# A change to a kernel

A Trainium2 kernel in raw Bass. Each change is traced through the code before it is run; then its result is given, and at the end why.

## The inputs

From the reference program:

~~~python
D_MODEL = 1024
BATCH = 1
SEQ = 256
DEPTH = 2
HEAD_DIM = 64
MOBA_HEADS = 8
SWA_HEADS = 8
SWA_KV_HEADS = 2
MOBA_WIDTH = MOBA_HEADS * HEAD_DIM
SWA_WIDTH = SWA_HEADS * HEAD_DIM
SWA_KV_WIDTH = SWA_KV_HEADS * HEAD_DIM
MIX_WIDTH = MOBA_WIDTH + SWA_WIDTH
IN_WIDTH = 3 * MOBA_WIDTH + SWA_WIDTH + 2 * SWA_KV_WIDTH
MOBA_BLOCK = 256
MOBA_TOPK = 3
MOBA_Q_CHUNK = 32
SWA_WINDOW = 128
D_FF = -(-8 * D_MODEL // (3 * 256)) * 256
ROPE_THETA = 10000.0
EPS = 1e-6
NEG_INF = -1e30
SPLIT_OFFSETS = [MOBA_WIDTH, 2 * MOBA_WIDTH, 3 * MOBA_WIDTH,
                 3 * MOBA_WIDTH + SWA_WIDTH, 3 * MOBA_WIDTH + SWA_WIDTH + SWA_KV_WIDTH]
kernel_name = "hymba_moba_swa_sink_sandwich_trunk"
_drawn_inputs = setup_inputs
def setup_inputs(seed: int = 0) -> dict:
    key = jax.random.key(seed)
    ks = jax.random.split(key, 16)
    f32 = jnp.float32
    def nrm(k, shape, scale):
        return jax.random.normal(k, shape, f32) * scale
    def gain(k, width):
        return 1.0 + 0.05 * jax.random.normal(k, (DEPTH, width), f32)
    return {
        "x": jax.random.normal(ks[0], (BATCH, SEQ, D_MODEL), f32),
        "w_in": nrm(ks[1], (DEPTH, D_MODEL, IN_WIDTH), D_MODEL ** -0.5),
        "b_in": nrm(ks[2], (DEPTH, IN_WIDTH), 0.02),
        "w_out": nrm(ks[3], (DEPTH, MIX_WIDTH, D_MODEL), MIX_WIDTH ** -0.5),
        "g_attn_pre": gain(ks[4], D_MODEL),
        "g_attn_post": gain(ks[5], D_MODEL),
        "g_moba_out": gain(ks[6], MOBA_WIDTH),
        "g_swa_out": gain(ks[7], SWA_WIDTH),
        "attn_sinks": nrm(ks[8], (DEPTH, SWA_HEADS), 0.5),
        "g_ffn_pre": gain(ks[9], D_MODEL),
        "g_ffn_post": gain(ks[10], D_MODEL),
        "w_gate": nrm(ks[11], (DEPTH, D_MODEL, D_FF), D_MODEL ** -0.5),
        "w_up": nrm(ks[12], (DEPTH, D_MODEL, D_FF), D_MODEL ** -0.5),
        "w_down": nrm(ks[13], (DEPTH, D_FF, D_MODEL), D_FF ** -0.5),
    }
def setup_inputs(seed=0):
    import zlib
    import numpy as np
    out = dict(_drawn_inputs(seed))
    spreads = {}
    factors = {'attn_sinks': 3.348}
    for name, (base, spread) in spreads.items():
        noise = np.random.default_rng([zlib.crc32(name.encode()), seed]).standard_normal(out[name].shape)
        drawn = base * np.exp(spread * noise) if base else spread * noise
        out[name] = __import__('jax').numpy.asarray(drawn.astype(out[name].dtype))
    for name, factor in factors.items():
        out[name] = (out[name] * factor).astype(out[name].dtype)
    return out
~~~

## The kernel

This version passes the check below. Parts that the changes do not touch are left out, as marked.

~~~python
from contextlib import ExitStack
import concourse.bass as bass
from concourse import mybir
F32 = mybir.dt.float32
F32R = mybir.dt.float32r
BF16 = mybir.dt.bfloat16
ACT = mybir.ActivationFunctionType
ALU = mybir.AluOpType
AX = mybir.AxisListType
P = 128
D = 1024
T = 2
SEQ = P * T
HEAD = 64
HEADS = 8
GROUP = HEADS * HEAD
KV = 2 * HEAD
IN = 4 * GROUP + 2 * KV
# ... lines 19 to 23 left out
MOBA, SWA = 0, 1
BLOCK = 2048
BLOCKS = [("in", 0, 8, 3 * GROUP + GROUP, 256)]
for col in (3 * GROUP, GROUP, 0, 2 * GROUP):
# ... lines 28 to 37 left out
KF_OWN = 20
BLOCKS += [("down", k, 2, 0, D) for k in range(0, KF, 2)]
NB = len(BLOCKS)
PROJ_COLS = [(4 * GROUP, 256), (3 * GROUP, BANK), (GROUP, BANK), (0, BANK), (2 * GROUP, BANK)]
# ... lines 42 to 47 left out
def before(b, slots=SLOTS):
# ... lines 49 to 55 left out
def completes(b, t):
# ... lines 57 to 61 left out
    if k0 + nk < D // P:
# ... lines 63 to 65 left out
class Order:
    def __init__(self, names):
        self.names = list(names)
        self.at = {n: i for i, n in enumerate(self.names)}
# ... lines 70 to 74 left out
    def before(self, L, name):
        return L * self.n + self.at[name]
    def done(self, L, name):
        return L * self.n + self.at[name] + 1
HOLDS = [[] for _ in range(8)]
for ci in range(5):
    for t in range(T):
        HOLDS[2 - 2 * t + ci % 2].append(("proj", ci, t))
for c in range(2):
    HOLDS[2 + c].append(("out", 0, c))
    HOLDS[c].append(("out", 1, c))
for c in range(FFN_CHUNKS):
    for t in range(T):
        HOLDS[2 - 2 * t].append(("gate", c, t))
        HOLDS[3 - 2 * t].append(("up", c, t))
for c in range(2):
    HOLDS[2 + c].append(("down", 0, c))
    HOLDS[c].append(("down", 1, c))
for j in range(2):
    HOLDS[4 + j].append(("ht", 0, j, 1))
    for g in (SWA, MOBA):
# ... lines 96 to 103 stand in the diff
def trunk(nc, x_in, b_in, g_attn_pre, g_attn_post, g_moba, g_swa, sinks_in,
          g_ffn_pre, g_ffn_post, w_blocks, cos_in, sin_in, xT_first_in, xT_second_in, out):
    depth = b_in.shape[0]
    with ExitStack() as ctx:
        def sb(name, shape, dt=F32):
            return ctx.enter_context(nc.sbuf_tensor(name, shape, dt))
        def sem(name):
            return ctx.enter_context(nc.semaphore(name))
        x = sb("x", [P, T, D])
        actT = {s: sb("actT_" + s, [P, D // P, SEQ], F32R) for s in "hl"}
        fT = {s: sb("fT_" + s, [P, KF_OWN, SEQ], F32R) for s in "hl"}
        raw = sb("raw", [P, RAW, BLOCK])
        w = {s: sb("w_" + s, [P, SLOTS, BLOCK], F32R) for s in "hl"}
        bias = sb("bias", [P, 2, BANK])
        gain_ffn = bias[:].rearrange("p a n -> p (a n)")
        gain_a = sb("gain_a", [P, D])
        gain_b = sb("gain_b", [P, D])
        work = sb("work", [P, 11, BANK])
        stage = work[:, 0, :]
        roped = {(ci, t): work[:, 1 + (T * ci + t - T) % 3, :] for ci in range(1, 4) for t in range(T)}
        probs = work[:, 4:6, :]
        probsT = work[:, 6:8, :]
        o = [work[:, 8 + t, :] for t in range(T)]
        roped.update({(0, t): o[t][:, 0:KV] for t in range(T)})
        rope_tmp = work[:, 10, :]
        y = [work[:, 0:2, :], work[:, 4:6, :]]
        work_row = work[:].rearrange("p a n -> p (a n)")
        xT_row = [work_row[:, 4 * BANK - D // P:4 * BANK + D], work_row[:, 4 * BANK + D:4 * BANK + 2 * D]]
        xT = [work_row[:, 4 * BANK + t * D:4 * BANK + (t + 1) * D].rearrange("p (k n) -> p k n", n=P) for t in range(T)]
        gT = work_row[:, 4 * BANK - D // P:4 * BANK]
        still = work[:, 9, :].bitcast(BF16)
# ... lines 135 to 140 stand in the diff
        kT = {MOBA: sb("kT_0", [P, 4, SEQ]), SWA: sb("kT_1", [P, 1, SEQ])}
        ident = sb("ident", [P, P])
        masks = sb("masks", [P, 4, P], BF16)
        cos = sb("cos", [P, T, HEAD // 2])
        sin = sb("sin", [P, T, HEAD // 2])
        sinks = sb("sinks", [P, 2, 4])
        neg_max = sb("neg_max", [P, 2, T, 2, 4])
        row_sum = sb("row_sum", [P, 2, T, 2, 4])
        top = sb("top", [P, 2, 4])
        sink_exp = sb("sink_exp", [P, 2, 4])
        norms = sb("norms", [P, 16])
        ss_x, rstd_x = norms[:, 0:2], norms[:, 2:4]
        ss_y, rstd_y = norms[:, 4:8].rearrange("p (t c) -> p t c", t=T), norms[:, 8:10]
        ss_o, rstd_o = norms[:, 10:12], norms[:, 12:14]
        constants = sb("constants", [P, 2])
        minus_half, eps = constants[:, 0:1], constants[:, 1:2]
        junk = [[silu[t].bitcast(BF16) for t in range(T)], [rope_tmp.bitcast(BF16)] * T]
        bank = [ctx.enter_context(nc.psum_tensor(f"bank{b}", [P, BANK], F32)) for b in range(8)]
        x_in_done = [sem(f"x_in_done{t}") for t in range(T)]
        xT_in_done = [sem(f"xT_in_done{t}") for t in range(T)]
        still_ready = sem("still_ready")
        part_in = {(b, p): sem(f"part_in{b}_{p}") for b in EARLY for p in range(len(EARLY[b]) - 1)}
        hiT_first = [sem(f"hiT_first{t}") for t in range(T)]
        loT_first = [sem(f"loT_first{t}") for t in range(T)]
# ... lines 165 to 171 left out
        gain_b_in = sem("gain_b_in")
# ... lines 173 to 179 left out
        full = [sem(f"full{b}") for b in range(8)]
        drained = [sem(f"drained{b}") for b in range(8)]
        hiT_ready = sem("hiT_ready")
        x_ready = sem("x_ready")
        rows_ready = sem("rows_ready")
        squares_x = sem("squares_x")
        rstd_x_ready = sem("rstd_x_ready")
        squares_y = sem("squares_y")
        rstd_y_ready = sem("rstd_y_ready")
        rotated = sem("rotated")
        max_ready = sem("max_ready")
        sink_arg_ready = sem("sink_arg_ready")
        sink_exp_ready = sem("sink_exp_ready")
        probsT_used = sem("probsT_used")
        o_ready = sem("o_ready")
        rstd_o_ready = sem("rstd_o_ready")
        o_scaled = sem("o_scaled")
# ... lines 197 to 202 stand in the diff
        pool_step = sem("pool_step")
        dve_step = sem("dve_step")
        HELD = [Order(names) for names in HOLDS]
        RAW_IN = [Order([b for b in range(NB) if slot(b, RAW) == n]) for n in range(RAW)]
        USED = Order([b for b in range(NB) if not completes(b, T - 1)])
        tiles = [(ph, t) for ph in range(2) for t in range(T)]
        X_READY, ROWS, SQ_X, R_X, R_Y = (Order(tiles) for _ in range(5))
        SQ_Y = Order([(ph, t, c) for ph, t in tiles for c in range(2)])
        groups = [(SWA, 0), (SWA, 1), (MOBA, 0), (MOBA, 1)]
        O_READY, R_O, O_SCALED = (Order(groups) for _ in range(3))
        later = [(1, 1), (2, 0), (2, 1), (3, 0), (3, 1)]
        turns = [(0, 0), (1, 0), (0, 1)] + later
        def turned(L, key):
            return len(turns) * L + turns.index(key) + 1
        rounds = [(g, r) for g in (SWA, MOBA) for r in range(3)]
        MAX = Order(rounds)
        PV = Order([(g, r, j) for g, r in rounds for j in range(2) if r == 1 or j == 0])
        SINK_ARG, SINK_EXP = Order([0, 1]), Order([0, 1])
        HIT = Order([("ht", 0, 0, 0), ("ht", 0, 0, 1), ("ht", 0, 1, 0), ("ht", 0, 1, 1), ("mix", SWA, 0),
                     ("mix", SWA, 1), ("mix", MOBA, 0), ("mix", MOBA, 1), ("ht", 1, 0, 0), ("ht", 1, 0, 1),
                     ("ht", 1, 1, 0), ("ht", 1, 1, 1)])
        F_PARTS = Order([(c, t) for c in range(FFN_CHUNKS) for t in range(T)])
        def transposed(name):
            if name[0] == "ht":
                return actT, 4 * name[3], 4, name[2]
            if name[0] == "mix":
# ... lines 229 to 238 left out
        def f_part(s, c, t):
            dst, k, nk, _ = transposed(("ft", c, t))
            return dst[s][:, k:k + nk, tokens(t)].rearrange("p k (i b) -> p k i b", b=32)
# ... lines 242 to 246 left out
        def broadcast(row, width):
            return row.rearrange("(a n) -> a n", a=1).broadcast_to([P, width])
        block = ctx.enter_context(nc.Block())
        @block.sync
        def _(sp):
            def place_free(sem, count):
                sp.wait_ge(sem, count)
                sp.sem_inc(places_free, 1)
            def load_block(L, b, wait=True):
                r = slot(b, RAW)
                if wait:
                    place_free(lo_ready, L * NB + before(b, RAW) + 1)
                sp.dma_start(raw[:, r, :], w_blocks[L, b]).then_inc(raw_in[r], 16)
            def load_bias(L, ci):
                col, n = PROJ_COLS[ci]
                sp.dma_start(bias[:, ci % 2, 0:n], broadcast(b_in[L, col:col + n], n)).then_inc(bias_in[ci % 2], 16)
            def load_sinks(L):
                sp.dma_start(sinks[:].rearrange("p j i -> p (j i)"), broadcast(sinks_in[L], HEADS)
                             ).then_inc(sinks_loaded, 16)
            def projected(L, ci, t):
                name = ("proj", ci, t)
                place_free(drained[BANK_OF[name]], HELD[BANK_OF[name]].done(L, name) + 1)
            def load_part(b, p):
                cols = early_cols(b, p)
                sp.dma_start(raw[:, b, cols], w_blocks[0, b, :, cols]).then_inc(part_in.get((b, p), raw_in[b]), 16)
            sp.dma_start(xT_row[0], xT_first_in).then_inc(xT_in_done[0], 16)
            load_part(0, 0)
            load_part(0, 1)
            sp.dma_start(xT_row[1], xT_second_in).then_inc(xT_in_done[1], 16)
            load_part(0, 2)
            load_part(1, 0)
            load_part(1, 1)
            load_block(0, 2, wait=False)
            load_bias(0, 0)
            sp.dma_start(cos[:], cos_in.rearrange("(t p) n -> p t n", p=P)).then_inc(tables_in, 16)
            sp.dma_start(sin[:], sin_in.rearrange("(t p) n -> p t n", p=P)).then_inc(tables_in, 16)
            sp.dma_start(x[:, 0, :], x_in[0, 0:P, :]).then_inc(x_in_done[0], 16)
            load_block(0, 3)
            sp.dma_start(x[:, 1, :], x_in[0, P:SEQ, :]).then_inc(x_in_done[1], 16)
            load_sinks(0)
            load_bias(0, 1)
            for L in range(depth):
                for b in range(RAW + 1, NB):
                    load_block(L, b)
                    if b == 6:
# ... lines 292 to 298 stand in the diff
                    if b == 9:
                        projected(L, 1, 1)
                        load_bias(L, 3)
# ... lines 302 to 307 stand in the diff
                    if b == 24:
                        place_free(x_ready, X_READY.done(L, (0, 1)))
                        sp.dma_start(gain_b[:], broadcast(g_ffn_post[L], D)).then_inc(gain_b_in, 16)
                if L < depth - 1:
                    following = L + 1
                    place_free(rows_ready, ROWS.done(L, (1, 1)))
                    sp.dma_start(gain_a[:], broadcast(g_attn_pre[following], D)).then_inc(gain_a_in, 16)
                    load_bias(following, 0)
                    load_bias(following, 1)
                    load_sinks(following)
                    for b in range(RAW + 1):
                        load_block(following, b)
            sp.wait_ge(x_ready, X_READY.done(depth - 1, (1, 0)))
            sp.dma_start(out[0, tokens(0), :], x[:, 0, :]).then_inc(out_done, 16)
            for c in range(2):
                sp.wait_ge(half_ready, c + 1)
                cols = slice(c * BANK, (c + 1) * BANK)
                sp.dma_start(out[0, tokens(1), cols], x[:, 1, cols]).then_inc(out_done, 16)
            sp.wait_ge(out_done, 16 * 3)
        @block.gpsimd
        def _(pool):
# ... lines 329 to 331 left out
            for t in range(T):
                for half in range(2):
                    b = BANK_OF["ht", 0, t, half]
                    HELD[b].tick(("ht", 0, t, half))
                    pool.sem_inc(full[b], 1)
                    pool.sem_inc(drained[b], 1)
                    HIT.tick(("ht", 0, t, half))
# ... lines 339 to 355 left out
            def link(L, ins):
                n_step[0] += 1
                ins.then_inc(pool_step, 1)
                pool.wait_ge(pool_step, n_step[0])
            def rms_x(L, ph, t):
                pool.wait_ge(squares_x, SQ_X.done(L, (ph, t)))
                nc.gpsimd.tensor_tensor(ss_x[:, t:t + 1], ss_x[:, t:t + 1], eps, ALU.add).then_inc(eps_added, 1)
                pool.wait_ge(eps_added, R_X.done(L, (ph, t)))
                nc.gpsimd.tensor_tensor(rstd_x[:, t:t + 1], ss_x[:, t:t + 1], minus_half, ALU.pow
                                        ).then_inc(rstd_x_ready, 1)
                R_X.tick((ph, t))
# ... lines 367 to 371 left out
                nc.gpsimd.tensor_tensor(rstd_y[:, t:t + 1], ss_y[:, t, 0:1], minus_half, ALU.pow
                                        ).then_inc(rstd_y_ready, 1)
                R_Y.tick((ph, t))
            def rms_o(L, g, t):
                b = BANK_OF["pv", g, t]
                pool.wait_ge(drained[b], HELD[b].done(L, ("pv", g, t)) + 1)
                link(L, nc.gpsimd.tensor_tensor(ss_o[:, t:t + 1], ss_o[:, t:t + 1], eps, ALU.add))
                nc.gpsimd.tensor_tensor(rstd_o[:, t:t + 1], ss_o[:, t:t + 1], minus_half, ALU.pow
                                        ).then_inc(rstd_o_ready, 1)
                R_O.tick((g, t))
            def exchange(L, c, t):
                pool.wait_ge(squares_ready[t], f_count(L, c))
                if L or c:
                    pool.wait_ge(f_lo_ready, F_PARTS.before(L, (c, t)) - 1)
                n = 32 * f_blocks(c)
                for i in range(4):
                    for j in range(4):
# ... lines 389 to 399 stand in the diff
                rms_y(L, 0, 0)
                rms_x(L, 1, 0)
                rms_y(L, 0, 1)
                rms_x(L, 1, 1)
                for c in range(FFN_CHUNKS):
                    for t in range(T):
                        exchange(L, c, t)
                rms_y(L, 1, 0)
                if L < depth - 1:
                    rms_x(L + 1, 0, 0)
                rms_y(L, 1, 1)
                if L < depth - 1:
                    rms_x(L + 1, 0, 1)
                assert n_step[0] == (L + 1) * PER_LAYER, n_step
        @block.scalar
        def _(act):
            def hi(L, b, wait=True):
# ... lines 417 to 419 left out
                if last < 0 and completes(last % NB, T - 1):
                    pass
                elif completes(last % NB, T - 1):
                    name = completes(last, T - 1)[-1]
                    act.wait_ge(full[BANK_OF[name]], HELD[BANK_OF[name]].done(L, name))
# ... lines 425 to 441 left out
            def hiT(L, name):
                b = BANK_OF[name]
                dst, k, nk, t = transposed(name)
                act.wait_ge(full[b], HELD[b].done(L, name))
                nc.scalar.activation(dst["h"][:, k:k + nk, tokens(t)],
# ... lines 447 to 449 left out
            def hi_f(L, c, t):
                act.wait_ge(crossed_in[t], f_count(L, c))
                nc.scalar.activation(f_part("h", c, t), f_view(c, t), ACT.Copy).then_inc(f_hi_ready, 1)
                F_PARTS.tick((c, t))
            def sum_x(L, ph, t):
                into = junk[ph][t] if (L, ph) != (0, 0) else work[:, 9 * t, :].bitcast(BF16)
                nc.scalar.activation(into, x[:, t, :], ACT.Square, scale=D ** -0.5,
                                     accum_out=ss_x[:, t:t + 1]).then_inc(squares_x, 1)
                SQ_X.tick((ph, t))
            def sum_y(L, ph, t, halves=(0, 1)):
                for c in halves:
                    name = ("down" if ph else "out", t, c)
                    b = BANK_OF[name]
                    act.wait_ge(full[b], HELD[b].done(L, name))
                    nc.scalar.activation(y[t][:, c, :], bank[b][:], ACT.Square, scale=D ** -0.5,
                                         accum_out=ss_y[:, t, c:c + 1]).then_inc(squares_y, 1)
                    SQ_Y.tick((ph, t, c))
# ... lines 467 to 473 stand in the diff
            def exps(L, g, r):
                t, pairs = ROUNDS[r]
                keys = P * (t + 1)
                act.wait_ge(max_ready, MAX.done(L, (g, r)))
                for j in range(2):
                    if (g, r) != (SWA, 0):
                        pg, pr = rounds[rounds.index((g, r)) - 1]
                        act.wait_ge(full[4 + j], HELD[4 + j].done(L, ("pt", pg, pr, j)))
                    for n, i in enumerate(pairs):
                        last = nc.scalar.activation(probs[:, j, n * keys:(n + 1) * keys],
                                                    bank[4 + j][:, n * keys:(n + 1) * keys], ACT.Exp,
                                                    bias=neg_max[:, g, t, j, i:i + 1], scale=1.0,
                                                    accum_out=row_sum[:, g, t, j, i:i + 1])
                    last.then_inc(drained[4 + j], 1)
            def keep_probsT(L, g, r):
                for j in range(2):
                    act.wait_ge(full[4 + j], HELD[4 + j].done(L, ("pt", g, r, j)))
                    if (g, r) != (SWA, 0):
# ... lines 492 to 494 left out
                        else:
                            act.wait_ge(full[7], HELD[7].done(L, ("pv", pg, ROUNDS[pr][0])))
# ... lines 497 to 501 left out
            def sum_o(L, g, t):
                b = BANK_OF["pv", g, t]
                act.wait_ge(o_ready, O_READY.done(L, (g, t)))
                nc.scalar.activation(bank[b][:], o[t], ACT.Square, scale=GROUP ** -0.5, accum_out=ss_o[:, t:t + 1]
                                     ).then_inc(drained[b], 1)
            def silus(L, c, t):
                n = min(BANK, FF - c * BANK)
                b = BANK_OF["gate", c, t]
                act.wait_ge(full[b], HELD[b].done(L, ("gate", c, t)))
                if c == 0:
                    act.wait_ge(rstd_x_ready, R_X.done(L, (1, t)))
                else:
                    bu = BANK_OF["up", c - 1, t]
                    act.wait_ge(drained[bu], HELD[bu].done(L, ("up", c - 1, t)) + 1)
# ... lines 516 to 531 left out
            act.wait_ge(full[BANK_OF["proj", 0, 0]], HELD[BANK_OF["proj", 0, 0]].done(0, ("proj", 0, 0)))
            sum_x(0, 0, 1)
            for L in range(depth):
                if L == 0:
                    after(L, 0)
                    keep_qk(L, 0, 0)
                    keep_qk(L, 1, 0)
                    after(L, 1)
                    after(L, 2)
                else:
                    hiT(L, ("ht", 0, 1, 0))
                    hiT(L, ("ht", 0, 1, 1))
                    keep_qk(L, 0, 0)
                    keep_qk(L, 1, 0)
                    after(L, 0)
                    after(L, 1)
                    after(L, 2)
                exps(L, SWA, 0)
                sink_exps(L, 0)
                keep_qk(L, 0, 1)
                keep_probsT(L, SWA, 0)
                after(L, 3)
                keep_qk(L, 1, 1)
                if L:
                    after(L, 4)
                exps(L, SWA, 1)
                if L == 0:
# ... lines 559 to 568 stand in the diff
                after(L, 6)
                sum_o(L, SWA, 1)
                keep_qk(L, 3, 1)
                exps(L, MOBA, 0)
                hiT(L, ("mix", SWA, 0))
                keep_probsT(L, MOBA, 0)
                after(L, 7)
                exps(L, MOBA, 1)
                hiT(L, ("mix", SWA, 1))
                sum_o(L, MOBA, 0)
                keep_probsT(L, MOBA, 1)
                after(L, 8)
                hiT(L, ("mix", MOBA, 0))
                exps(L, MOBA, 2)
                keep_probsT(L, MOBA, 2)
                sum_o(L, MOBA, 1)
                sum_y(L, 0, 0)
                after(L, 9)
                hiT(L, ("mix", MOBA, 1))
# ... lines 588 to 590 left out
                hiT(L, ("ht", 1, 0, 0))
                hiT(L, ("ht", 1, 0, 1))
# ... lines 593 to 598 left out
                hiT(L, ("ht", 1, 1, 0))
                hiT(L, ("ht", 1, 1, 1))
# ... lines 601 to 625 left out
                if L < depth - 1:
# ... lines 627 to 629 left out
                    hiT(L + 1, ("ht", 0, 0, 0))
                    hiT(L + 1, ("ht", 0, 0, 1))
# ... lines 632 to 639 left out
        def _(dve):
            PER_LAYER = 20
            n_step = [0]
            def link(L, ins):
                n_step[0] += 1
                ins.then_inc(dve_step, 1)
# ... lines 646 to 667 left out
            def loT(L, name):
                b = BANK_OF[name]
                dst, k, nk, t = transposed(name)
                dve.wait_ge(hiT_ready, HIT.done(L, name))
                nc.vector.tensor_tensor(dst["l"][:, k:k + nk, tokens(t)],
                                        bank[b][:, 0:nk * P].rearrange("p (k n) -> p k n", k=nk),
                                        dst["h"][:, k:k + nk, tokens(t)].bitcast(F32), ALU.subtract
# ... lines 675 to 684 left out
            def project(L, ci, t):
                b = BANK_OF["proj", ci, t]
                n = PROJ_COLS[ci][1]
                if t == 0:
                    dve.wait_ge(bias_in[ci % 2], (L * (3 - ci % 2) + ci // 2 + 1) * 16)
                if ci == 0:
                    dve.wait_ge(rstd_x_ready, R_X.done(L, (0, t)))
                dve.wait_ge(full[b], HELD[b].done(L, ("proj", ci, t)))
                dst = v[MOBA][:, t, :] if ci == 4 else stage
                if ci < 4 and (L, ci, t) != (0, 0, 0):
                    dve.wait_ge(rotated, turned(L, (ci, t)) - 1)
                if ci == 0:
                    n = KV
                    nc.vector.scalar_tensor_tensor(v[SWA][:, t, :], bank[b][:, KV:2 * KV], rstd_x[:, t:t + 1],
                                                   bias[:, 0, KV:2 * KV], ALU.mult, ALU.add)
                nc.vector.scalar_tensor_tensor(dst[:, 0:n], bank[b][:, 0:n], rstd_x[:, t:t + 1],
                                               bias[:, ci % 2, 0:n], ALU.mult, ALU.add).then_inc(drained[b], 1)
                if ci < 4:
                    rotate(L, ci, t, n)
            def rotate(L, ci, t, n):
                half = HEAD // 2
                heads = n // HEAD
                b = BANK_OF["proj", ci, t]
                if (L, ci, t) == (0, 0, 0):
# ... lines 709 to 716 stand in the diff
                s = sin[:, t, :].unsqueeze(1).unsqueeze(1).broadcast_to(whole)
                straight, crossed = (m[:, 0:n].rearrange("p (h a d) -> p h a d", a=2, d=half)
                                     for m in (stage, rope_tmp))
                nc.vector.tensor_tensor(crossed, straight, s, ALU.mult)
                link(L, nc.vector.tensor_tensor(straight, straight, c, ALU.mult))
                straight, crossed = (m[:, 0:n].rearrange("p (j i d) -> p j i d", j=2, d=HEAD) for m in (stage, rope_tmp))
                dst = roped[ci, t][:, 0:n].rearrange("p (i j d) -> p j i d", j=2, d=HEAD)
                nc.vector.tensor_tensor(dst[:, :, :, 0:half], straight[:, :, :, 0:half], crossed[:, :, :, half:HEAD],
# ... lines 725 to 730 stand in the diff
                i = slice(pairs[0], pairs[0] + n)
                keys = P * (t + 1)
                if t == 0:
                    mask = masks[:, 1:2, :]
                else:
                    mask = masks[:, 0:2, :] if g == MOBA else masks[:, 2:4, :]
                mask = mask.rearrange("p a n -> p (a n)")
                if g == SWA and r == 0:
                    dve.wait_ge(sinks_loaded, (L + 1) * 16)
                for j in range(2):
                    dve.wait_ge(full[4 + j], HELD[4 + j].done(L, ("scores", g, r, j)))
                    for q, head in enumerate(pairs):
                        own = bank[4 + j][:, q * keys:(q + 1) * keys]
                        ins = nc.vector.tensor_tensor_reduce(
                            own, own, mask, SCALE, sinks[:, j, head:head + 1] if g == SWA else NEG,
                            ALU.add, ALU.max, top[:, j, head:head + 1])
                link(L, ins)
# ... lines 748 to 755 left out
            def normalise(L, g, t):
                b = BANK_OF["pv", g, t]
                sums = row_sum[:, g, t, :, :].rearrange("p j i -> p (j i)")
                dve.wait_ge(full[b], HELD[b].done(L, ("pv", g, t)))
# ... lines 760 to 768 left out
            def scale_o(L, g, t):
                if (g, t) == (SWA, 0):
                    dve.wait_ge(gain_a_in, (L * 3 + 2) * 16)
                dve.wait_ge(rstd_o_ready, R_O.done(L, (g, t)))
                nc.vector.scalar_tensor_tensor(o[t], o[t], rstd_o[:, t:t + 1], gain_a[:, g * GROUP:(g + 1) * GROUP],
                                               ALU.mult, ALU.mult).then_inc(o_scaled, 1)
                O_SCALED.tick((g, t))
            def scale_y(L, ph, t):
                for c in range(2):
                    name = ("down" if ph else "out", t, c)
                    b = BANK_OF[name]
                    if (t, c) == (0, 0):
                        dve.wait_ge(gain_b_in, (L * 2 + ph + 1) * 16)
                    dve.wait_ge(squares_y, SQ_Y.done(L, (ph, t, c)))
                    nc.vector.tensor_tensor(y[t][:, c, :], bank[b][:], gain_b[:, c * BANK:(c + 1) * BANK], ALU.mult
                                            ).then_inc(drained[b], 1)
            def update_x(L, ph, t):
                b = BANK_OF["down" if ph else "out", t, 1]
                dve.wait_ge(drained[b], HELD[b].done(L, ("down" if ph else "out", t, 1)) + 1)
# ... lines 788 to 791 left out
            def finish_x():
                name = ("down", 1, 1)
                b = BANK_OF[name]
                dve.wait_ge(drained[b], HELD[b].done(depth - 1, name) + 1)
# ... lines 796 to 800 left out
            def swiglu(L, c, t):
                n = min(BANK, FF - c * BANK)
                b = BANK_OF["up", c, t]
                dve.wait_ge(full[b], HELD[b].done(L, ("up", c, t)))
                bg = BANK_OF["gate", c, t]
                dve.wait_ge(drained[bg], HELD[bg].done(L, ("gate", c, t)) + 1)
# ... lines 807 to 810 left out
            def squares_f(L, c, t):
                b = BANK_OF["up", c, t]
                n = P * f_blocks(c)
                dve.wait_ge(drained[b], HELD[b].done(L, ("up", c, t)) + 1)
# ... lines 815 to 830 left out
            loT_early(1, 0)
            lo_early(0, 2)
            loT_early(1, 1)
            lo_early(1, 0)
            lo_early(1, 1)
            lo(0, 2)
            for L in range(depth):
                if L == 0:
                    project(L, 0, 0)
                    lo(L, 3)
                    project(L, 1, 0)
                    project(L, 0, 1)
                    after(L, 0)
                    maxima(L, SWA, 0)
                    project(L, 1, 1)
                    after(L, 1)
                    after(L, 2)
# ... lines 848 to 853 stand in the diff
                    loT(L, ("ht", 0, 1, 0))
                    loT(L, ("ht", 0, 1, 1))
                    project(L, 1, 0)
                    project(L, 0, 1)
                    after(L, 0)
                    after(L, 1)
# ... lines 860 to 869 stand in the diff
                maxima(L, SWA, 2)
                if L == 0:
                    after(L, 3)
                scale_o(L, SWA, 0)
                after(L, 4)
                project(L, 3, 1)
                normalise(L, SWA, 1)
                after(L, 5)
                maxima(L, MOBA, 0)
                project(L, 4, 0)
                scale_o(L, SWA, 1)
                loT(L, ("mix", SWA, 0))
                after(L, 6)
                after(L, 7)
                normalise(L, MOBA, 0)
                maxima(L, MOBA, 1)
                project(L, 4, 1)
                loT(L, ("mix", SWA, 1))
                scale_o(L, MOBA, 0)
                after(L, 8)
                loT(L, ("mix", MOBA, 0))
# ... lines 891 to 895 left out
                loT(L, ("mix", MOBA, 1))
# ... lines 897 to 899 left out
                loT(L, ("ht", 1, 0, 0))
                loT(L, ("ht", 1, 0, 1))
# ... lines 902 to 908 left out
                loT(L, ("ht", 1, 1, 0))
                loT(L, ("ht", 1, 1, 1))
# ... lines 911 to 934 left out
                for t in range(T):
# ... lines 936 to 944 left out
                if L < depth - 1:
# ... lines 946 to 948 left out
                    loT(L + 1, ("ht", 0, 0, 0))
                    loT(L + 1, ("ht", 0, 0, 1))
# ... lines 951 to 961 left out
        def _(pe):
            def claim(L, name):
                b = BANK_OF[name]
                HELD[b].tick(name)
                pe.wait_ge(drained[b], HELD[b].before(L, name) + 1)
                return bank[b]
            def landed(L, name):
                b = BANK_OF[name]
                pe.wait_ge(drained[b], HELD[b].done(L, name) + 1)
            def multiply(L, t, b, halves=(0, 1)):
# ... lines 972 to 988 left out
                left, at = (fT, k0) if m == "down" else (actT, k0)
                if m == "down" and k0 >= KF_OWN:
                    left, at = actT, k0 - KF_OWN
# ... lines 992 to 997 left out
                for k, s, r, name in steps:
                    c = name[2] if m == "down" else 0
                    ins = nc.tensor.matmul(bank[BANK_OF[name]][:, 0:n], left[s][:, at + k, tokens(t)],
# ... lines 1001 to 1003 left out
                    if name in final and k == nk - 1 and (s, r) == ("l", "h"):
                        ins.then_inc(full[BANK_OF[name]], 1)
                if t == T - 1 and halves[-1] == 1 and not final:
                    ins.then_inc(block_used, 1)
                    USED.tick(b)
            def early(b, t, p, *products, last=False):
# ... lines 1010 to 1012 left out
                for s, r in products:
# ... lines 1014 to 1017 left out
                    for k in range(*EARLY[b][p]):
# ... lines 1019 to 1022 left out
                        ins = nc.tensor.matmul(bank[BANK_OF[name]][:, 0:n], actT[s][:, k, tokens(t)], right[r][:, k, :],
                                               start=first,
                                               stop=last and (s, r) == products[-1] and k == nk - 1)
                return ins
            def warm(n):
                pe.wait_ge(still_ready, 1)
                for _ in range(n):
                    nc.tensor.matmul(bank[5][:], still[:, 0:P], still[:, P:P + BANK], start=True, stop=True)
            def transpose(L, name, src, n):
                out_ = claim(L, name)
                for q in range(n):
                    ins = nc.tensor.transpose(out_[:, q * P:(q + 1) * P], src(q), ident[:])
                ins.then_inc(full[BANK_OF[name]], 1)
            def rows(L, ph, t):
                pe.wait_ge(rows_ready, ROWS.done(L, (ph, t)))
                for half in range(2):
                    transpose(L, ("ht", ph, t, half), lambda q: y[t][:, half, q * P:(q + 1) * P], 4)
            def qk(L, ci, t):
                pe.wait_ge(rotated, turned(L, (ci, t)))
                transpose(L, ("qk", ci, t), lambda q: roped[ci, t][:, q * P:(q + 1) * P], 1 if ci == 0 else 4)
            def scores(L, g, r):
# ... lines 1044 to 1051 stand in the diff
                    for j in range(2):
                        side = slice(j * HEAD, (j + 1) * HEAD)
                        last = n == len(pairs) - 1
                        ins = nc.tensor.matmul(bank[4 + j][:, n * keys:(n + 1) * keys], qT[g][side, i, tokens(t)],
                                               kT[g][side, i if g == MOBA else 0, 0:keys], start=n == 0, stop=last)
                        if last:
                            ins.then_inc(full[4 + j], 1)
            def probs_transposed(L, g, r, j):
                pe.wait_ge(drained[4 + j], HELD[4 + j].done(L, ("scores", g, r, j)) + 1)
                transpose(L, ("pt", g, r, j), lambda q: probs[:, j, q * P:(q + 1) * P], 4)
            def values(L, g, r, j):
                t, pairs = ROUNDS[r]
                if r < 2 and j == 0:
                    claim(L, ("pv", g, t))
                landed(L, ("pt", g, r, j))
                b = BANK_OF["pv", g, t]
                blocks = t + 1
                if j == 0:
                    ci = 0 if g == SWA else 4
                    landed(L, ("proj", ci, t))
                for n, i in enumerate(pairs):
                    h = 4 * j + i
                    cols = slice(h * HEAD, (h + 1) * HEAD) if g == MOBA else slice(j * HEAD, (j + 1) * HEAD)
                    for kb in range(blocks):
                        at = (n * blocks + kb) * P
                        for side in range(2):
                            rows = slice(side * HEAD, (side + 1) * HEAD)
                            ins = nc.tensor.matmul(bank[b][rows, h * HEAD:(h + 1) * HEAD],
                                                   probsT[:, j, at + side * HEAD:at + (side + 1) * HEAD],
                                                   v[g][:, kb, cols], start=kb == 0, stop=kb == blocks - 1)
                if j == 1 and r != 1:
                    ins.then_inc(full[b], 1)
                else:
                    ins.then_inc(probsT_used, 1)
                    PV.tick((g, r, j))
            def mix(L, g, t):
                pe.wait_ge(o_scaled, O_SCALED.done(L, (g, t)))
                transpose(L, ("mix", g, t), lambda q: o[t][:, q * P:(q + 1) * P], 4)
            def f_landed(L, c):
                pe.wait_ge(f_lo_ready, F_PARTS.done(L, (c, T - 1)))
            def rows_landed(L, ph, t):
                for half in range(2):
                    landed(L, ("ht", ph, t, half))
# ... lines 1095 to 1101 left out
            early(0, 0, 2, hl, last=True).then_inc(full[BANK_OF["proj", 0, 0]], 1)
            early(0, 1, 2, hh, hl)
            early(0, 1, 2, lh, last=True).then_inc(full[BANK_OF["proj", 0, 1]], 1)
# ... lines 1105 to 1114 left out
            for L in range(depth):
                if L == 0:
# ... lines 1117 to 1119 left out
                    qk(L, 0, 0)
                    multiply(L, 1, 3, (0,))
                    qk(L, 1, 0)
                    multiply(L, 1, 3, (1,))
                    scores(L, SWA, 0)
                    qk(L, 0, 1)
                else:
# ... lines 1127 to 1131 left out
                    qk(L, 0, 0)
# ... lines 1133 to 1135 left out
                    qk(L, 1, 0)
                    multiply(L, 1, 1)
                    multiply(L, 1, 2)
                    scores(L, SWA, 0)
                    multiply(L, 1, 3)
                    qk(L, 0, 1)
                multiply(L, 0, 4)
                probs_transposed(L, SWA, 0, 0)
                multiply(L, 1, 4, (0,))
                probs_transposed(L, SWA, 0, 1)
                qk(L, 1, 1)
                values(L, SWA, 0, 0)
                values(L, SWA, 0, 1)
                multiply(L, 1, 4, (1,))
                scores(L, SWA, 1)
                multiply(L, 0, 5)
                multiply(L, 0, 6, (0,))
# ... lines 1153 to 1164 stand in the diff
                multiply(L, 1, 6, (1,))
                values(L, SWA, 2, 0)
                values(L, SWA, 2, 1)
                multiply(L, 0, 7)
                qk(L, 3, 0)
                multiply(L, 0, 8, (0,))
                scores(L, MOBA, 0)
                qk(L, 3, 1)
                multiply(L, 0, 8, (1,))
                multiply(L, 1, 7, (0,))
                mix(L, SWA, 0)
                multiply(L, 1, 7, (1,))
                probs_transposed(L, MOBA, 0, 0)
                probs_transposed(L, MOBA, 0, 1)
                multiply(L, 1, 8)
                values(L, MOBA, 0, 0)
                values(L, MOBA, 0, 1)
                scores(L, MOBA, 1)
                landed(L, ("mix", SWA, 0))
                multiply(L, 0, 9, (0,))
                mix(L, SWA, 1)
# ... lines 1186 to 1192 left out
                mix(L, MOBA, 0)
                scores(L, MOBA, 2)
                landed(L, ("mix", SWA, 1))
                multiply(L, 1, 9, (0,))
                landed(L, ("mix", MOBA, 0))
# ... lines 1198 to 1206 left out
                mix(L, MOBA, 1)
                multiply(L, 1, 10, (1,))
                landed(L, ("mix", MOBA, 1))
# ... lines 1210 to 1242 left out
def kernel(**inputs):
# ... lines 1244 to 1247 left out
    names = ["x", "b_in", "g_attn_pre", "g_attn_post", "g_moba_out", "g_swa_out",
# ... lines 1249 to 1261 left out
    turned = arrays["x"].reshape(T, P, D // P, P).transpose(0, 3, 2, 1).reshape(T, P, D)
    gains = arrays["g_attn_pre"][0].reshape(D // P, P).T
    arrays["x_first_transposed"] = np.ascontiguousarray(np.concatenate([gains, turned[0]], axis=1))
    arrays["x_second_transposed"] = np.ascontiguousarray(turned[1])
    args = [nc.dram_tensor("in_" + n, a.shape, mybir.dt.from_np(a.dtype), kind="ExternalInput").ap()
            for n, a in arrays.items()]
    args.append(nc.dram_tensor("out", (1, SEQ, D), F32, kind="ExternalOutput").ap())
# ... lines 1269 to 1271 left out
~~~

## The check

Each version is built for the chip and then run in the instruction-level simulator with its race detector on. The run must end, and the outputs must be finite and agree with the reference within bounds. A version can fail by a data race, a semaphore race, a deadlock, NaN or inf, wrong values, a read of memory that it has not written, or a refusal by the build. The simulator fills memory that was never written with NaN and refuses most reads of bytes that still belong to an earlier tile.

## Change 1, to the kernel above

~~~diff
--- before.py
+++ after.py
@@ -96,8 +96,7 @@
         for r in range(3):
             HOLDS[4 + j] += [("scores", g, r, j), ("pt", g, r, j)]
     HOLDS[4 + j].append(("ht", 1, j, 1))
-HOLDS[6] += [("ht", 0, 0, 0), ("qk", 0, 0), ("qk", 1, 0), ("qk", 0, 1), ("qk", 1, 1), ("qk", 2, 0), ("qk", 2, 1),
-             ("qk", 3, 0), ("qk", 3, 1), ("mix", SWA, 0), ("mix", SWA, 1), ("mix", MOBA, 0), ("mix", MOBA, 1),
+HOLDS[6] += [("ht", 0, 0, 0), ("qk", 0, 0), ("qk", 1, 0), ("qk", 0, 1), ("qk", 1, 1), ("qk", 3, 0), ("qk", 3, 1), ("mix", SWA, 0), ("mix", SWA, 1), ("mix", MOBA, 0), ("mix", MOBA, 1),
              ("ht", 1, 0, 0)]
 HOLDS[7] += [("ht", 0, 1, 0), ("pv", SWA, 0), ("pv", SWA, 1), ("pv", MOBA, 0), ("pv", MOBA, 1), ("ht", 1, 1, 0)]
 BANK_OF = {name: b for b in range(8) for name in HOLDS[b]}
@@ -135,6 +134,7 @@
         silu = [work[:, 6 + t, :] for t in range(T)]
         f = [work[:, 8 + t, :] for t in range(T)]
         squares = [work[:, 2 + t, :] for t in range(T)]
+        k_squares = [gain_b[:, t * GROUP:(t + 1) * GROUP] for t in range(T)]
         crossed = [work[:, 4 + t, :] for t in range(T)]
         v = {MOBA: sb("v_moba", [P, T, GROUP]), SWA: sb("v_swa", [P, T, KV])}
         qT = {g: sb(f"qT_{g}", [P, 4, SEQ]) for g in (MOBA, SWA)}
@@ -197,6 +197,8 @@
         eps_added = sem("eps_added")
         half_ready = sem("half_ready")
         squares_ready = [sem(f"squares_ready{t}") for t in range(T)]
+        k_squares_ready = sem("k_squares_ready")
+        k_crossed = sem("k_crossed")
         crossed_in = [sem(f"crossed_in{t}") for t in range(T)]
         f_hi_ready = sem("f_hi_ready")
         f_lo_ready = sem("f_lo_ready")
@@ -292,7 +294,6 @@
                         place_free(rows_ready, ROWS.done(L, (0, 1)))
                         sp.dma_start(gain_a[:, 0:GROUP], broadcast(g_moba[L], GROUP)).then_inc(gain_a_in, 16)
                         sp.dma_start(gain_a[:, GROUP:D], broadcast(g_swa[L], GROUP)).then_inc(gain_a_in, 16)
-                        sp.dma_start(gain_b[:], broadcast(g_attn_post[L], D)).then_inc(gain_b_in, 16)
                     if b == 7:
                         projected(L, 0, 1)
                         load_bias(L, 2)
@@ -302,6 +303,8 @@
                     if b == 11:
                         projected(L, 2, 1)
                         load_bias(L, 4)
+                        place_free(k_crossed, T * (L + 1))
+                        sp.dma_start(gain_b[:], broadcast(g_attn_post[L], D)).then_inc(gain_b_in, 16)
                     if b == 15:
                         projected(L, 4, 1)
                         sp.dma_start(gain_ffn, broadcast(g_ffn_pre[L], D)).then_inc(gain_ffn_in, 16)
@@ -389,11 +392,23 @@
                         ins = nc.gpsimd.tensor_copy(crossed[t][32 * j:32 * j + 32, i * n:(i + 1) * n],
                                                     squares[t][32 * i:32 * i + 32, j * n:(j + 1) * n])
                 ins.then_inc(crossed_in[t], 1)
+            def cross_k(L, t):
+                pool.wait_ge(k_squares_ready, T * L + t + 1)
+                square = k_squares[t].rearrange("p (i c b) -> p i c b", i=4, b=32)
+                for a in range(4):
+                    for c in range(4):
+                        at = t * P + 32 * a
+                        ins = nc.gpsimd.tensor_copy(kT[MOBA][32 * c:32 * c + 32, :, at:at + 32],
+                                                    square[32 * a:32 * a + 32, :, c, :])
+                ins.then_inc(k_crossed, 1)
+                pool.wait_ge(k_crossed, T * L + t + 1)
             pool.wait_ge(const_ready, 8)
             rms_x(0, 0, 0)
             rms_x(0, 0, 1)
             for L in range(depth):
+                cross_k(L, 0)
                 rms_o(L, SWA, 0)
+                cross_k(L, 1)
                 rms_o(L, SWA, 1)
                 rms_o(L, MOBA, 0)
                 rms_o(L, MOBA, 1)
@@ -467,7 +482,7 @@
             def keep_qk(L, ci, t):
                 b = BANK_OF["qk", ci, t]
                 act.wait_ge(full[b], HELD[b].done(L, ("qk", ci, t)))
-                dst = (kT[SWA], qT[SWA], kT[MOBA], qT[MOBA])[ci]
+                dst = {0: kT[SWA], 1: qT[SWA], 3: qT[MOBA]}[ci]
                 n = dst.shape[1]
                 nc.scalar.activation(dst[:, :, tokens(t)], bank[b][:, 0:n * P].rearrange("p (i n) -> p i n", i=n),
                                      ACT.Copy).then_inc(drained[b], 1)
@@ -559,10 +574,8 @@
                     after(L, 4)
                 sum_o(L, SWA, 0)
                 keep_probsT(L, SWA, 1)
-                keep_qk(L, 2, 0)
                 exps(L, SWA, 2)
                 sink_exps(L, 1)
-                keep_qk(L, 2, 1)
                 keep_probsT(L, SWA, 2)
                 after(L, 5)
                 keep_qk(L, 3, 0)
@@ -709,8 +722,11 @@
                     dve.wait_ge(tables_in, 32)
                 if (ci, t) in ((2, 1), (3, 0), (3, 1)):
                     past = {(2, 1): (1, 0), (3, 0): (1, 1), (3, 1): (2, 0)}[ci, t]
-                    held = BANK_OF[("qk", *past)]
-                    dve.wait_ge(full[held], HELD[held].done(L, ("qk", *past)))
+                    if past == (2, 0):
+                        dve.wait_ge(k_squares_ready, T * L + 1)
+                    else:
+                        held = BANK_OF[("qk", *past)]
+                        dve.wait_ge(full[held], HELD[held].done(L, ("qk", *past)))
                 dve.wait_ge(drained[b], HELD[b].done(L, ("proj", ci, t)) + 1)
                 whole = [P, heads, 2, half]
                 c = cos[:, t, :].unsqueeze(1).unsqueeze(1).broadcast_to(whole)
@@ -725,6 +741,9 @@
                                         ALU.subtract)
                 nc.vector.tensor_tensor(dst[:, :, :, half:HEAD], straight[:, :, :, half:HEAD], crossed[:, :, :, 0:half],
                                         ALU.add).then_inc(rotated, 1)
+            def square_k(L, t):
+                dve.wait_ge(rotated, turned(L, (2, t)))
+                nc.vector.transpose(k_squares[t], roped[2, t]).then_inc(k_squares_ready, 1)
             def maxima(L, g, r):
                 t, pairs = ROUNDS[r]
                 n = len(pairs)
@@ -848,6 +867,7 @@
                     normalise(L, SWA, 0)
                     maxima(L, SWA, 1)
                     project(L, 2, 0)
+                    square_k(L, 0)
                 else:
                     project(L, 0, 0)
                     lo(L, 3)
@@ -860,10 +880,12 @@
                     maxima(L, SWA, 0)
                     project(L, 1, 1)
                     project(L, 2, 0)
+                    square_k(L, 0)
                     after(L, 2)
                     normalise(L, SWA, 0)
                     maxima(L, SWA, 1)
                 project(L, 2, 1)
+                square_k(L, 1)
                 if L:
                     after(L, 3)
                 project(L, 3, 0)
@@ -1044,8 +1066,11 @@
                 t, pairs = ROUNDS[r]
                 keys = P * (t + 1)
                 last_q, last_k = (("qk", 1, t), ("qk", 0, t)) if g == SWA else (("qk", 3, t), ("qk", 2, t))
-                for name in (last_q, last_k):
-                    landed(L, name)
+                landed(L, last_q)
+                if g == SWA:
+                    landed(L, last_k)
+                else:
+                    pe.wait_ge(k_crossed, T * L + t + 1)
                 for j in range(2):
                     claim(L, ("scores", g, r, j))
                 for n, i in enumerate(pairs):
@@ -1153,12 +1178,10 @@
                 probs_transposed(L, SWA, 1, 0)
                 multiply(L, 0, 6, (1,))
                 probs_transposed(L, SWA, 1, 1)
-                qk(L, 2, 0)
                 values(L, SWA, 1, 0)
                 values(L, SWA, 1, 1)
                 scores(L, SWA, 2)
                 multiply(L, 1, 5)
-                qk(L, 2, 1)
                 multiply(L, 1, 6, (0,))
                 probs_transposed(L, SWA, 2, 0)
                 probs_transposed(L, SWA, 2, 1)
~~~

### Trace

1. The hunks, in order.
- `HOLDS[6]`: `("qk", 2, 0)` and `("qk", 2, 1)` leave bank 6; counts of `full[6]` and `drained[6]` shrink.
- `k_squares[t]`: columns `t*512:(t+1)*512` of `gain_b`.
- New semaphores `k_squares_ready`, `k_crossed`.
- SP: the `g_attn_post` load into `gain_b` moves from `b == 6` to `b == 11`, behind `k_crossed`.
- GpSimd: `cross_k`, 16 copies from `k_squares[t]` into `kT[MOBA]`.
- ScalarE: `keep_qk` takes a dict; both `keep_qk(L, 2, t)` go.
- DVE: `rotate` of (3, 1) waits on `k_squares_ready`; `square_k` transposes `roped[2, t]` into `k_squares[t]`, three call sites.
- PE: MOBA `scores` waits on `k_crossed`; both `qk(L, 2, t)` go.

2. Values. The old path gave `kT[p, q, t*128 + r] = roped[r, q*128 + p]`. The Trainium skill, "VectorE: DVE Perf Modes", says the DVE transpose turns each 32×32 block separately. So `square[32a + b, i, c, r'] = roped[32a + r', 128i + 32c + b]`. The copy puts it at `kT[32c + b, i, t*128 + 32a + r']`. With p = 32c + b and r = 32a + r' this is the old content. First trip a = 0, c = 0, t = 0: partitions 0:32 to 0:32, columns 0:32. Middle a = 1, c = 2: partitions 32:64 to 64:96, columns 32:64. Last, t = 1, a = c = 3: columns 224:256, inside SEQ = 256. Both sides are [32, 4, 32].

3. Legality. `k_squares`, `roped` and `kT[MOBA]` are SBUF and fp32, so GpSimd touches no PSUM. The transpose is [128, 512] to [128, 512], both dimensions multiples of 32, one input starting at partition 0. The copies start at partitions 0, 32, 64, 96 and take partitions from dim 0 only. On a GpSimd copy between different quadrants the Trainium skill does not say; `exchange` contains that form. No buffer is added.

4. New counts. `k_squares_ready` is raised by DVE alone, in order (L,0), (L,1): values 1, 2, 3, 4. `cross_k` waits `T*L + t + 1`, the same values. `k_crossed` is raised by the last copy and then awaited by `pool.wait_ge(k_crossed, T * L + t + 1)`, so increments never overlap. It sits on the last of 16 copies only; `exchange` signals likewise, and each core serves its share in order. SP waits 2 in layer 0 and 4 in layer 1. PE waits 1 for t = 0 and 2 for t = 1 in layer 0, and the t = 1 count covers both key halves.

5. Reuse of `roped`. The slot is `1 + (2*ci + t - 2) % 3`: (1,0)→1, (1,1)→2, (2,0)→3, (2,1)→1, (3,0)→2, (3,1)→3. `square_k` reads after `dve.wait_ge(rotated, turned(L, (2, t)))`, so the rotation has landed. (3,1) overwrites slot 3 behind `k_squares_ready >= T*L + 1`, the transpose of (2,0). Slot 1 of (2,1) is also `y[0]`'s second half. Its next writer is `sum_y(L, 0, 0)` on ScalarE, which follows `exps(L, MOBA, 2)`; that hangs on MOBA t = 1 scores, `k_crossed`, and thus on the transpose. Both slots are covered.

6. `gain_b` in layer 0. The transposes are its first writers and cover all 1024 columns. The load at `b == 11` waits `k_crossed >= 2`, after both readers. `scale_y(0, 0, 0)` waits `gain_b_in >= 16`; the `b == 24` load gives 32. The order of the two loads per layer is kept, so `(L*2 + ph + 1) * 16` holds.

7. `gain_b` in layer 1: is the transpose ordered after the last read of `g_ffn_post`? `scale_y(0, 1, t)` reads `gain_b[:, c*BANK:(c+1)*BANK]` on DVE and raises `drained[b]`. `update_x` waits on DVE for `drained[b]` of ("down", t, 1), which is the c = 1 read. The c = 0 read raises `drained[2]` for t = 0 and `drained[0]` for t = 1. `project(1, 0, 0)` waits `full[2]` and `project(1, 0, 1)` waits `full[0]`; PE fills those banks only after `claim` on those `drained` counts, if `multiply` claims in its left-out lines. Both precede `square_k(1, 0)` on DVE. The transpose also waits for a later DVE instruction through `rotated`. The DMA write of `b == 24` was awaited by DVE through `gain_b_in`. The overwrite is ordered.

8. `kT[MOBA]` in layer 1. The copies overwrite what layer 0's MOBA scores read. `cross_k(1, 0)` hangs on `square_k(1, 0)`, which follows DVE's `maxima(0, MOBA, r)` waits on `full[4 + j]` for those scores. The call for r = 2 is in left-out lines; later waits on PE projections of layer 1 cover it too, since matmuls finish in program order per the Trainium skill, "TensorE: Matmul & The Clock Gate".

9. Waits removed with `qk(L, 2, t)`: `rotated` for (2,t) and two claims on bank 6. Waits removed with `keep_qk(L, 2, t)`: `full[6]`. The holds now run (1,1), (3,0), (3,1), mix; `claim` of (3,0) waits for `keep_qk(L, 1, 1)` draining, and `HELD` is recomputed from `HOLDS`. `BANK_OF["qk", 2, t]` is no longer looked up: `past == (2, 0)` branches first, and `last_k` is only landed for SWA. What did PE lose in between? `values(L, SWA, 1, 0)` reads `v[SWA]` behind `landed(L, ("proj", 0, 1))`, and `scores(L, SWA, 2)` lands (1,1) and (0,1) itself. `exps(L, SWA, 2)` and `keep_probsT(L, SWA, 2)` keep their own waits. `qk(L, 3, 0)` waits on a `rotated` count above both removed ones.

10. Deadlock through GpSimd. The order is `cross_k(L,0)`, `rms_o(SWA,0)`, `cross_k(L,1)`, `rms_o(SWA,1)`. DVE reaches `square_k(L,0)` and `square_k(L,1)` needing from GpSimd only what was issued earlier, `rstd_x` among it. `scale_o(L, SWA, 0)` comes after both. `rms_o(SWA,0)` needs `sum_o(L, SWA, 0)`, which needs `normalise(L, SWA, 0)` and ScalarE's earlier steps, none tied to `k_crossed`. `rms_o(SWA,1)` follows a `cross_k(L,1)` that is already free.

11. Deadlock through SP. At `b == 11` SP blocks until `k_crossed >= 2(L+1)`, holding blocks 12 onward. The chain needs `project(L, 2, 1)`, which SP already awaited in `projected(L, 2, 1)`, then `rotate` and `square_k`, next on DVE. ScalarE's `after(L, 3)` and `after(L, 4)` precede `sum_o(SWA,0)`; which block `after` converts is in left-out lines. PE uses blocks up to 6 in this stretch, and a lookahead from 4 to block 12 would exceed the printed pacing, where block 11 is loaded only around projection (2,1). `load_bias(L, 4)` is issued before the new wait. No cycle shows.

12. Weighing. Values match, counts agree, and no cycle or unordered pair appears in the printed lines. The riskiest new access is the transpose overwriting `gain_b` in layer 1, closed by DVE's waits on `drained` in `update_x` and `full` in `project`; next is the moved DMA, closed by `place_free(k_crossed, T * (L + 1))`. The remaining doubt lies in the left-out lines and the single increment after 16 copies. The version is expected to pass.

Verdict before the run: it passes the check (chance of passing: 77 in 100).

### Result

The version failed with a data race.

~~~text
RaceCondition: Serialization hazard (Pool instruction with Q7 core 2 writing SBUF partitions 32-47 then Pool instruction with Q7 core 0 writing SBUF partitions 32-47): the earlier instruction is Pool instruction #35 and engine Pool is only synchronized with Pool instructions through #34 when the current instruction issues; two Q7 cores both reading, or both writing, the same 16 SBUF partitions at the same time can corrupt data and hang the Pool engine (seen on trn2 hardware). Make the Pool engine wait for the earlier instruction's completion before it issues the current one.
Earlier instruction:
I-463 :  PL TensorTensor wait:S[pool_step]>=1 out=[dt.float32@norms_set+12:[[16, 128], [1, 1]]] in=[dt.float32@norms_set+10:[[16, 128], [1, 1]], dt.float32@constants_set:[[2, 128], [1, 1]]] op=AluOpType.pow  update:S[rstd_o_ready]++1
Current instruction:
I-466 :  PL TensorCopy out=[dt.float32@kT_0_set+32896:[[1024, 32], [256, 4], [1, 32]]] in=[dt.float32@gain_b_set+544:[[1024, 32], [128, 4], [1, 32]]] 
~~~

## Trying a fix

The current `TensorCopy` writes `kT_0_set+32896` = 32*1024 + 128: t = 1, a = 0, c = 1, partitions 32:64. Cores count from the operand's start, so core 0 writes 32-47. The earlier instruction, #35, is the `ALU.pow` of `rms_o(L, SWA, 0)`; it starts at partition 0, so core 2 writes 32-47. Its `pool_step` wait covers only #34. It raises `rstd_o_ready`, which Pool never awaits, and `k_squares_ready` does not depend on it. The new line `cross_k(L, 1)` after `rms_o` sets this off. `cross_k(L, 0)` is safe: its transpose follows `project(L, 0, 1)`, which awaited `rstd_x_ready`; its end awaits `k_crossed`. A repair that keeps the order must make Pool await #35. Waiting before `cross_k(L, 1)` keeps the order; moving the call up would also do, but delays `rms_o`.

~~~diff
--- before.py
+++ after.py
@@ -409,4 +409,5 @@
                 cross_k(L, 0)
                 rms_o(L, SWA, 0)
+                pool.wait_ge(rstd_o_ready, R_O.done(L, (SWA, 0)))
                 cross_k(L, 1)
                 rms_o(L, SWA, 1)
~~~

Pool now issues no copy of `cross_k(L, 1)` before #35 has completed. The awaited count is raised by the preceding Pool instruction: 1 in layer 0 and 5 in layer 1; the next increment comes after the wait. No cycle or buffer is added. All 32-partition copies use cores 0 and 1, so they agree among themselves. Left-out users of `places_free`, which gains an increment at `b == 11`, are the main remaining risk, but a pass is favoured. Chance of passing: 84 in 100.

The patched version passed the check.

The pass confirms that the wait before `cross_k(L, 1)` closes the reported pair and that its counts and the extra `places_free` increment stop nothing in this check; the patched version was not run on a chip. The patch cures the fault and keeps the whole change. It gives up only the overlap of the pow with the copies of `cross_k(L, 1)`. The printed lines show no other place to mend.

## Why change 1 failed

The deciding rule comes from the message: two cores must not both write, or both read, the same 16 partitions at once, here even in different tensors. The Trainium skill, "GPSIMD Engine Reference", says that consecutive Pool instructions are no barrier between cores. Before the change the `rms_o` calls stood together, and their full-width instructions gave each partition to the same core. The message reports corruption and hangs on trn2.

The trace in hindsight. Step 10 wrote out the decisive order, "`cross_k(L,0)`, `rms_o(SWA,0)`, `cross_k(L,1)`", but tested it only for deadlock. No step asked whether the pow ending `rms_o` had completed before the partition-shifting copies issued.

Step 3 leaned on "`exchange` contains that form" and stopped short: a form that works in one place says nothing of what precedes it in another. `exchange` is likely protected through `squares_ready`, since `silus` waits on `rstd_x_ready`; the call order that settles this is left out.

Step 4's "each core serves its share in order" is right for one core and orders nothing between cores. Its single increment after 16 copies, doubted in step 12, stays in the patched version. Step 12's "no cycle or unordered pair appears in the printed lines" is false: both halves of the reported pair are printed. The block indices of step 2, the slots of step 5 and the semaphore counts of step 4 recount correctly.

To carry over. The Q7 cores are counted from the start partition of the operand. When two GpSimd compute instructions both read, or both write, the same 16 partitions through different cores, check that the Pool queue waits, directly or through another engine, for the earlier one's completion before it issues the later one, even if the two touch different tensors.
